# A change to a kernel

A Trainium2 kernel in raw Bass. Each change is traced through the code before it is run; then its result is given, and at the end why.

## The inputs

From the reference program:

~~~python
D_MODEL = 1024
BATCH = 1
SEQ = 1024
DEPTH = 1
SSM_GROUP = 16
SSM_STATE = 64
SSM_WIDTH = D_MODEL // 2
SSM_GROUPS = SSM_WIDTH // SSM_GROUP
HEAD_DIM = 64
ATTN_PATTERNS = ((128, 1), (512, 4), (2048, 16))
N_PATTERNS = len(ATTN_PATTERNS)
HEADS_PER_PATTERN = (D_MODEL // 2) // HEAD_DIM
N_ATTN_HEADS = N_PATTERNS * HEADS_PER_PATTERN
ATTN_WIDTH = N_ATTN_HEADS * HEAD_DIM
ATTN_OUT = HEADS_PER_PATTERN * HEAD_DIM
BLOCK = 128
N_IN = SSM_WIDTH + 3 * ATTN_WIDTH + 2 * D_MODEL
D_FF = 2816
CONV_WIDTH = 3
EPS = 1e-6
kernel_name = "hybrid_s5_dilated_attn_convffn"
_drawn_inputs = setup_inputs
def setup_inputs(seed: int = 0) -> dict:
    key = jax.random.key(seed)
    ks = jax.random.split(key, 24)
    f32 = jnp.float32
    def nrm(k, shape, scale):
        return jax.random.normal(k, shape, f32) * scale
    gp = (DEPTH, SSM_GROUPS, SSM_STATE)
    return {
        'x': nrm(ks[0], (BATCH, SEQ, D_MODEL), 1.0),
        'norm_mix_g': 1.0 + nrm(ks[1], (DEPTH, D_MODEL), 0.02),
        'w_in': nrm(ks[2], (DEPTH, D_MODEL, N_IN), D_MODEL ** -0.5),
        'ssm_lambda_re': -0.5 * jnp.exp(nrm(ks[3], gp, 0.05)),
        'ssm_lambda_im': jnp.broadcast_to(jnp.pi * jnp.arange(SSM_STATE, dtype=f32), gp) + nrm(ks[4], gp, 0.01),
        'ssm_log_dt': jax.random.uniform(ks[5], (DEPTH, SSM_GROUPS), f32, math.log(1e-3), math.log(1e-1)),
        'ssm_b_re': nrm(ks[6], (DEPTH, SSM_GROUPS, SSM_STATE, SSM_GROUP), (2 * SSM_GROUP) ** -0.5),
        'ssm_b_im': nrm(ks[7], (DEPTH, SSM_GROUPS, SSM_STATE, SSM_GROUP), (2 * SSM_GROUP) ** -0.5),
        'ssm_c_re': nrm(ks[8], (DEPTH, SSM_GROUPS, SSM_GROUP, SSM_STATE), SSM_STATE ** -0.5),
        'ssm_c_im': nrm(ks[9], (DEPTH, SSM_GROUPS, SSM_GROUP, SSM_STATE), SSM_STATE ** -0.5),
        'ssm_d': nrm(ks[10], (DEPTH, SSM_WIDTH), 1.0),
        'glu_w_val': nrm(ks[11], (DEPTH, SSM_WIDTH, D_MODEL), SSM_WIDTH ** -0.5),
        'glu_w_gate': nrm(ks[12], (DEPTH, SSM_WIDTH, D_MODEL), SSM_WIDTH ** -0.5),
        'q_norm_g': 1.0 + nrm(ks[13], (DEPTH, HEAD_DIM), 0.02),
        'k_norm_g': 1.0 + nrm(ks[14], (DEPTH, HEAD_DIM), 0.02),
        'w_attn_up': nrm(ks[15], (DEPTH, ATTN_OUT, D_MODEL), ATTN_OUT ** -0.5),
        'w_out': nrm(ks[16], (DEPTH, D_MODEL, D_MODEL), D_MODEL ** -0.5),
        'norm_ffn_g': 1.0 + nrm(ks[17], (DEPTH, D_MODEL), 0.02),
        'ffn_w_gate': nrm(ks[18], (DEPTH, D_MODEL, D_FF), D_MODEL ** -0.5),
        'ffn_w_up': nrm(ks[19], (DEPTH, D_MODEL, D_FF), D_MODEL ** -0.5),
        'ffn_conv_w': nrm(ks[20], (DEPTH, CONV_WIDTH, D_FF), CONV_WIDTH ** -0.5),
        'ffn_conv_b': nrm(ks[21], (DEPTH, D_FF), 0.01),
        'ffn_w_down': nrm(ks[22], (DEPTH, D_FF, D_MODEL), D_FF ** -0.5),
    }
def setup_inputs(seed=0):
    import zlib
    import numpy as np
    out = dict(_drawn_inputs(seed))
    spreads = {}
    factors = {'norm_mix_g': 6.747,
     'ssm_lambda_re': 8.0,
     'ssm_lambda_im': 2.804,
     'ssm_log_dt': 2.904,
     'ssm_b_re': 3.929,
     'ssm_b_im': 3.977,
     'ssm_c_re': 3.93,
     'ssm_c_im': 4.009,
     'q_norm_g': 8.0,
     'k_norm_g': 8.0,
     'norm_ffn_g': 3.701,
     'ffn_conv_b': 8.0}
    for name, (base, spread) in spreads.items():
        noise = np.random.default_rng([zlib.crc32(name.encode()), seed]).standard_normal(out[name].shape)
        drawn = base * np.exp(spread * noise) if base else spread * noise
        out[name] = __import__('jax').numpy.asarray(drawn.astype(out[name].dtype))
    for name, factor in factors.items():
        out[name] = (out[name] * factor).astype(out[name].dtype)
    return out
~~~

## The kernel

This version passes the check below. Parts that the changes do not touch are left out, as marked.

~~~python
from contextlib import ExitStack
import numpy as np
import concourse.bass as bass
from concourse import mybir
F32 = mybir.dt.float32
F32R = mybir.dt.float32r
ALU = mybir.AluOpType
ACT = mybir.ActivationFunctionType
P = 128
T = 1024
D = 1024
KC = D // P
HT = 512
DH = 64
HEADS = 8
HP = HEADS // 2
DIL = (1, 4, 16)
# ... lines 18 to 65 left out
def bass_hybrid_block(nc, xT, wblocks, wup, masks, consts, gmix, gffn, gqk, lam, bmat, cmat, dsk, cw, smallc, out):
    ctx = ExitStack()
    with ctx:
# ... lines 69 to 84 left out
        ident, blk_ones, ones = cst_s[:, 0], cst_s[:, 1], cst_s[:, 2]
# ... lines 86 to 133 left out
        with ExitStack() as s:
            sb = tensors(s)
            qkv_t = [[sb(f"{x}{g}", [P, T]) for x in ("qn", "kn", "vv")] for g in range(2)]
            sp = sb("sp", [P, 4, 2, 256])
            ptr = sb("ptr", [P, 2, HT])
            vt = sb("vt", [P, T])
            qkv_t.append([sb(f"{x}2", [P, T]) for x in ("qn", "kn", "vv")])
            qn, kn = ([t[i] for t in qkv_t] for i in range(2))
            vv = [t[2][:].rearrange("p (c d) -> p c d", d=P) for t in qkv_t]
# ... lines 143 to 150 left out
        with ExitStack() as s:
# ... lines 152 to 157 left out
            sd = sb("sd", [P, 2, 2, 8])
            utmp = sb("utmp", [P, CH, NCH])
            seed_t = sb("seed_t", [P, T])
            st_t = sb("st_t", [P, P])
# ... lines 162 to 248 left out
        negm, den = sd[:, 0], sd[:, 1]
        LAST = 3 * HP - 1
        bank = [ctx.enter_context(nc.psum_tensor(f"bank{i}", [P, HT], F32)) for i in range(8)]
        b_proj, b_nb, b_s, b_t, b_o = bank[0:2], bank[2], bank[3:5], bank[5], bank[6:8]
# ... lines 253 to 263 left out
        pev, sq_done, ss_done, rn_done, nrm_done = (sem(x) for x in ("pev", "sq_done", "ss_done", "rn_done", "nrm_done"))
        vt_done, vev_done = sem("vt_done"), sem("vev_done")
        s_done, smx_done, exp_done, t_done, tev, pv_done = (sem(x) for x in ("s_done", "smx_done", "exp_done", "t_done", "tev", "pv_done"))
        mask_in = [sem(f"mask_in{g}") for g in range(NPAT)]
        st_copied, st_out, new_in, wgt_in, wgt_exp, wgt_done, wgt_out = (
            sem(x) for x in ("st_copied", "st_out", "new_in", "wgt_in", "wgt_exp", "wgt_done", "wgt_out"))
        o_raw = sem("o_raw")
        mt_done, d_read, ab_in, merged = (sem(x) for x in ("mt_done", "d_read", "ab_in", "merged"))
# ... lines 272 to 283 left out
        t2_done, kt_ev, ln_done = sem("t2_done"), sem("kt_ev"), sem("ln_done")
# ... lines 285 to 312 left out
            return {I_A11: w[:, 0, 0:HT], I_A12: w[:, 0, HT:], "A21": w[:, 1, 0:HT], I_A22: w[:, 1, HT:],
                    I_S1: st[:, S_1], I_S2: st[:, S_2], I_S4: st[:, S_4], I_S3: st[:, S_3]}
        def conv_w(f2, p):
            return cws[:].rearrange("p (a b) c -> p b a c", b=2)[:, p, f2, :]
        def dbank(q, m):
            return bank[(3, 4, 5, 6) [m] if q % 2 == 0 else (7, 0, 1, 2)[m]][:]
        def down_weight(t):
            q, c = divmod(t, NK)
            if q in (M_1, M_2, M_4):
                rows = wblocks[116 + c + (NK if q != M_1 else 0)]
            else:
                rows = wsum_scr[0 if q in (M_6, M_7) else 1, c]
            return half(rows, 1 if q in (M_4, M_7, M_5) else 0)
        def b_part(c, k, h):
            return half(ff[:, c + NK * k, :], h)
        def down_act(t):
            q, c = divmod(t, NK)
            return b_part(c, *{M_1: (0, 0), M_2: (1, 0), M_6: (0, 0), M_7: (0, 1), M_5: (0, 1), M_4: (1, 0), M_3: (1, 1)}[q])
        def x1_part(d, m, h):
            return half((x1a, x1b)[d][:, m, :], h)
        def half(ap, h):
            return ap[:, h * HT:(h + 1) * HT]
        def by_residue(ap, g, h):
            dil = DIL[g]
            n = T // dil
            return ap.rearrange("p (r i) -> p i r", r=dil)[:, h * n // 2:(h + 1) * n // 2, :]
        def natural(ap, g, h):
            dil = DIL[g]
            v = ap.rearrange("p (i r) -> p r i", r=dil)
            return half(ap, h).rearrange("p (r i) -> p r i", r=1) if dil == 1 else v[:, h * dil // 2:(h + 1) * dil // 2, :]
        def in_chunk(ap, g):
            return ap[0:2 * KC].rearrange("p (r k) -> p k r", r=DIL[g])
        def by_token(ap, g):
            return ap[0:2 * KC].rearrange("p (k r) -> p k r", r=DIL[g])
        def merge_no(hp, ag):
            return 2 * hp + ag - 1
        def split2(ap, g):
            dil = DIL[g]
# ... lines 351 to 356 stand in the diff
                b = B_ALOOP + 10 * hp
                slot(3 * hp + 1, 1, b, 3 * hp, 0, hp)
                slot(3 * hp + 2, 2, b + 3, 3 * hp + 1, 1, hp)
                ublock(hp, b + 6)
                slot(3 * hp + 3, 0, b + 7, 3 * hp + 2, 2, hp)
            last = 3 * (HP - 1)
            slot(last + 1, 1, B_AEND, last, 0, HP - 1)
            slot(last + 2, 2, B_AEND + 3, last + 1, 1, HP - 1)
            slot(None, None, None, last + 2, 2, HP - 1)
        block = ctx.enter_context(nc.Block())
        @block.sync
        def _(sp_):
            def load(n, src, par, cols=1024, first=False):
                if not first:
                    sp_.wait_ge(lo_done, n - 1)
                sp_.dma_start(raw[par][:, 0:cols], src).then_inc(loaded[par], 16)
            sp_.dma_start(lam_s[:], lam).then_inc(lam_in, 16)
            sp_.dma_start(small[:], smallc).then_inc(small_in, 16)
            sp_.dma_start(gm[:], gmix).then_inc(gm_in, 16)
            for k in range(KC):
                if k < 2:
                    load(k, wblocks[k], k, first=True)
                sp_.dma_start(x0[:, k, :], xT[k]).then_inc(x_in[k], 16)
            for g in range(NPAT):
                sp_.dma_start(mask[g][:], masks[g, 0]).then_inc(mask_in[g], 16)
            load(2, wblocks[2], 0)
            def save_u(hp):
                sp_.wait_ge(pev, 20 * hp + 20)
                sp_.dma_start(u_scr.rearrange("(q c) t -> q c t", c=P)[hp],
                              utmp[:].rearrange("p j k -> p (j k)")).then_inc(u_out, 16)
            def load_bc(it):
                sp_.dma_start(b_in[:], bmat.rearrange("p a (b g) c -> b p a g c", g=GB)[it]).then_inc(bc_in, 16)
                sp_.dma_start(c_in[:], cmat.rearrange("p a (b g) c -> b p a g c", g=GB)[it]).then_inc(bc_in, 16)
            def load_uu(it):
                for n in range(CH):
                    sp_.dma_start(uu[GC * n:GC * (n + 1)],
                                  u_scr.rearrange("(b g c) (j k) -> j b c g k", g=GB, c=GC, k=NCH)[CH - 1 - n, it]).then_inc(u_in, 16)
            def load_rt(it):
# ... lines 395 to 397 left out
            def spread(a, hp, ag):
                sp_.wait_ge(st_copied, a + 1)
                if a:
                    sp_.wait_ge(new_in, 64 * a)
                sp_.dma_start(stat_scr.rearrange("i x (s q) -> (i x s) q", q=P), st_t[0:32, :]).then_inc(st_out, 16)
# ... lines 403 to 412 left out
            def weights(m):
# ... lines 414 to 419 left out
                for x in range(2):
                    sp_.dma_start(ab[DH * x:DH * (x + 1)], wgt_scr[:, x].unsqueeze(0).broadcast_to([DH, 2, T])).then_inc(ab_in, 16)
# ... lines 422 to 450 left out
            sp_.wait_ge(pv_done, 8 * 11)
# ... lines 452 to 457 left out
            sp_.wait_ge(nrm_done, 4 * 12)
# ... lines 459 to 584 left out
            def load_ff(g, rows, h=None):
                for f in rows:
                    x, y = ff[:, f, :], ff_scr[f]
                    if h is not None:
# ... lines 589 to 644 left out
        def _(pool):
# ... lines 646 to 658 left out
            def ssm_powers():
# ... lines 660 to 666 left out
                for u in range(2):
                    r, g = slice(NST * u, NST * (u + 1)), slice(NGROUP // 2 * u, NGROUP // 2 * (u + 1))
# ... lines 669 to 692 left out
            def ssm_signs():
                for dst, src, f in ((g_b, ei, -1.0), (g_c, ei, sgn), (g_d, er, -1.0)):
                    last = pool.tensor_scalar(dst[:].rearrange("p g n -> p n g"), src[:], f, None, ALU.mult)
# ... lines 696 to 720 left out
            def c_table(it, dst, x, y, lo_, n, done):
# ... lines 722 to 724 left out
                chain.link(pool.tensor_tensor(dst[:], cr, c0, ALU.mult))
                chain.link(pool.tensor_tensor(ttmp[:, :, 0:n], ci, c1, ALU.mult))
                chain.link(pool.tensor_tensor(dst[:], dst[:], ttmp[:, :, 0:n], ALU.add))
# ... lines 728 to 732 left out
            def qk_scale(n, g, b, gi):
                pool.wait_ge(rn_done, 4 * n + gi + 1)
                pool.wait_ge(pev, 2 * (b + gi // 2) + gi % 2 + 1)
                dst = by_residue((qn if gi < 2 else kn)[g][:, :], g, gi % 2)
                src = rn[:, gi % 2, :].rearrange("p (i r) -> p i r", r=DIL[g])
                pool.tensor_tensor(dst, dst, src, ALU.mult).then_inc(nrm_done, 1)
# ... lines 739 to 759 left out
            def rescale(a, ag, hp, h):
                nm = natural(num[:, :], ag, h)
                if ag == 1:
                    pool.wait_ge(d_read, 2 * a + 1)
# ... lines 764 to 767 left out
            def weigh(a, ag, hp, h):
                nm = natural(num[:, :], ag, h)
                pool.wait_ge(d_read, 2 * a + h + 2)
                pool.tensor_tensor(nm, nm, split2(t_num[:, h, :], ag), ALU.add).then_inc(merged, 1)
            def slot(n, g, b, a, ag, hp):
                par0 = {0: 0, 1: 1, 2: 0}.get(g)
                for j in range(12):
                    if n is not None and j % 4 == 0:
                        k = j // 4 + 1
                        lo(b + k, (par0 + k) % 2)
                    if n is not None and j in (4, 6, 8, 10):
# ... lines 779 to 791 left out
                    if n is None and j == 0:
# ... lines 793 to 795 left out
                    if n is None and j == 4:
                        lo(B_E1 + 1, 1)
                if n is None:
# ... lines 799 to 885 left out
        def _(pe):
# ... lines 887 to 898 left out
            def sum_squares(n, gi):
                pe.wait_ge(sql_done, 4 * n + gi + 1)
                nc.tensor.matmul(b_nb[:], ones_r[:], sqh[:, gi % 2, :], start=True, stop=False)
                nc.tensor.matmul(b_nb[:], ones_r[:], sql[:], start=False, stop=True).then_inc(ss_done, 1)
            def first():
                pe.wait_ge(cst_in, 16)
                for i in range(NWARM):
                    nc.tensor.matmul(b_o[1][:, 0:2 * P], ident, cst_s[:, 1:3], start=True, stop=True)
                for k in range(KC + LAG):
# ... lines 908 to 918 left out
                    if c >= 0:
                        for h in range(2):
                            last = mm3(b_s[h][:], 1, cols, [c], hhi, hlo, h, c == 0, c == KC - 1)
                            if c == KC - 1:
                                last.then_inc(groups, 1)
                    if k == KC - 1:
                        pe.wait_ge(xadd_done, KC - 1)
                        for h, bk in enumerate((b_t, b_nb)):
# ... lines 927 to 929 left out
                for i in range(4):
                    h, part = i // 2, i % 2
                    last = mm3(b_o[h][:], 0, cols, range(4 * part, 4 * part + 4), hhi, hlo, h, part == 0, part == 1)
                    if part:
                        last.then_inc(groups, 1)
                    if i:
                        pe.wait_ge(ln_done, i)
                    sum_squares(0, i)
            def ublock(hp, n):
                ready(n)
                for h in range(2):
                    pe.wait_ge(pev, 2 * n + h - 1)
                    mm3(b_proj[h][:], 1, cols, range(KC), hhi, hlo, h, True, True).then_inc(groups, 1)
            def quarter(n, par, i):
                h, part = i // 2, i % 2
                if part == 0:
                    if h == 0:
                        ready(n)
                    pe.wait_ge(pev, 2 * n + h - 1)
                last = mm3(b_proj[h][:], par, cols, range(4 * part, 4 * part + 4), hhi, hlo, h, part == 0, part == 1)
                if part == 1:
                    last.then_inc(groups, 1)
            def slot(n, g, b, a, ag, hp):
                par0 = {0: 0, 1: 1, 2: 0}.get(g)
                for j in range(12):
                    if n is None and j < 4:
                        quarter(B_U3, 1, j)
                    if n is None and j in GB0_STEPS:
                        quarter(B_E1, 0, GB0_STEPS.index(j))
                    if n is not None:
                        blk, h, part = j // 4, j // 2 % 2, j % 2
                        if part == 0:
                            if h == 0:
                                ready(b + blk)
                            pe.wait_ge(pev, 2 * (b + blk) + h - 1)
                        last = mm3(b_proj[h][:], (par0 + blk) % 2, cols, range(4 * part, 4 * part + 4), hhi, hlo, h,
                                   part == 0, part == 1)
                        if part == 1:
                            last.then_inc(groups, 1)
# ... lines 969 to 976 stand in the diff
                                pe.wait_ge(vev_done, 2 * a + 1)
                            for c in range(4):
                                last = nc.tensor.transpose(b_nb[:, c * P:(c + 1) * P], vt[:, (4 * j + c) * P:(4 * j + c + 1) * P], ident)
                            last.then_inc(vt_done, 1)
                    if n is not None and j in (3, 5, 7, 9):
# ... lines 982 to 1035 stand in the diff
            def tables(it, first=False):
                pe.wait_ge(tb_done, it + 1)
                if not first:
                    pe.wait_ge(y_ev, 2 * it)
                for sub in range(2):
                    for q4 in range(4):
                        gl = 4 * sub + q4
                        last = nc.tensor.transpose(bank[4 + sub][:, q4 * P:(q4 + 1) * P], tb[:, gl].rearrange("p n c -> p (n c)"), ident)
                    last.then_inc(tr_done, 1)
            def taps(it):
                pe.wait_ge(gt_done, it + 1)
                for sub in range(2):
                    for q4 in range(4):
                        gl = 4 * sub + q4
                        last = nc.tensor.matmul(bank[6 + sub][0:GC, q4 * P:(q4 + 1) * P], tb[:, gl, 0, :],
                                                gg[:, gl, 0:CH].rearrange("p n c -> p (n c)"), start=True, stop=True)
                last.then_inc(kt_done, 1)
            def chunk_inputs(it):
                pe.wait_ge(w1_done, 2 * it + 2)
                pe.wait_ge(kt_ev, it + 1)
                pe.wait_ge(u_in, 16 * CH * (it + 1))
                for sub in range(2):
                    for q4 in range(4):
                        gl = 4 * sub + q4
                        nc.tensor.matmul(bank[4 + 2 * sub][:, q4 * P:(q4 + 1) * P], w1[:, gl], uu[:, gl], start=True, stop=True)
                        last = nc.tensor.matmul(bank[5 + 2 * sub][:, q4 * P:(q4 + 1) * P], w1p[:, gl], uu[:, gl], start=True, stop=True)
                    last.then_inc(v_done, 1)
            def chunk_outputs(it):
                pe.wait_ge(state_done, it + 1)
                pe.wait_ge(m_in, 16 * CH * (it + 1))
                pe.wait_ge(gp_done, it + 1)
                for sub in range(2):
                    for q4 in range(4):
                        gl = 4 * sub + q4
                        ps = bank[4 + sub][:, q4 * P:(q4 + 1) * P]
                        nc.tensor.matmul(ps, mm_[:, gl], uu[:, gl], start=True, stop=False)
                        nc.tensor.matmul(ps, gg[:, gl, 1:].rearrange("p n c -> p (n c)"), ww[:, gl], start=False, stop=False)
                        last = nc.tensor.matmul(ps, gp[:, gl].rearrange("p n c -> p (n c)"), wt[:, gl], start=False, stop=True)
                    last.then_inc(y_done, 1)
            def gate(m, par, h, part, bk=None):
                if part == 0 and not bk:
                    pe.wait_ge(gpre, 2 * m + h - 1)
                last = mm3((bk or bank[h])[:], par, cols, range(4 * part, 4 * part + 4), hhi, hlo, h, part == 0, part == 1)
                if part:
                    last.then_inc(groups, 1)
            def up(m, par, h):
                pe.wait_ge(zb_done, 2 * m + h + 1)
                mm3(bank[2 + h][:], par, cols, range(HP), ohi, olo, h, True, True).then_inc(groups, 1)
            def e1(it, outputs=False):
                for p in range(2):
                    m, n = 2 * it + p, B_E1 + 4 * it + 2 * p
                    ready(n)
                    gate(m, 0, 0, 0)
                    if p == 0:
                        if outputs:
                            chunk_outputs(it - 1)
                        tables(it)
                    gate(m, 0, 0, 1)
                    gate(m, 0, 1, 0)
                    if p == 0:
                        taps(it)
                    gate(m, 0, 1, 1)
                    (chunk_inputs, chunk_outputs)[p](it)
                    ready(n + 1)
# ... lines 1100 to 1106 stand in the diff
            tables(0, first=True)
            gate(1, 1, 1, 0)
            gate(1, 1, 1, 1)
            pe.wait_ge(o_raw, 2)
            taps(0)
            chunk_inputs(0)
            ready(B_E1 + 2)
            for k in range(HP):
                pe.wait_ge(osplit, k + 1)
                for h in range(2):
                    if k == 0:
                        pe.wait_ge(zb_done, h + 1)
                        if h:
                            pe.wait_ge(gpre, 2 * 1 + 1)
                    last = mm3(bank[2 + h][:], 0, cols, [k], ohi, olo, h, k == 0, k == HP - 1)
                    if k == HP - 1:
                        last.then_inc(groups, 1)
            ready(B_E1 + 3)
            up(1, 1, 0)
            up(1, 1, 1)
            e1(1, outputs=True)
            e1(2)
            e1(3)
            for m in range(KC):
                ready(B_E2 + m)
                for h in range(2):
                    pe.wait_ge(gpre, 2 * KC + 2 * m + h - 1)
                    mm3(bank[h][:], m % 2, cols, range(KC), hhi, hlo, h, True, True).then_inc(groups, 1)
            pe.wait_ge(zb_done, 2 * KC + 2)
            for m in range(KC):
                ready(B_VG + m)
                for w in range(2):
                    for h in range(2):
                        pe.wait_ge(t2_done, 2 * m + h + 1)
                        for k in range(HP):
                            if m == w == h == 0:
                                pe.wait_ge(ysplit, k + 1)
                            last = mm3(bank[2 + 2 * w + h][:], m % 2, lambda k: (4 * w + k) * P, [k], yhi, ylo, h, k == 0, k == HP - 1)
# ... lines 1145 to 1196 left out
            def product(i, u, x):
                pe.wait_ge(lo_p, SLOTS * u + i)
                a, b = piece[i]
                for c in range(KC // 2):
                    r = slice(c * P, (c + 1) * P)
# ... lines 1202 to 1238 left out
            def down_free(q, m):
                if q == M_1 and m == 1:
                    pe.wait_ge(copied, NU)
                elif q == M_1 and m == 2:
                    pe.wait_ge(cdone, SUMS * (NU - 1) + N_G0)
                elif q == M_1 and m == 3:
                    pe.wait_ge(cdone, SUMS * (NU - 1) + N_U2)
                elif q == M_2 and m == 0:
                    pe.wait_ge(ff_done, 2 * NF + 4)
                elif q == M_3:
                    pe.wait_ge(down_snap, m + 1)
                elif q > M_3:
                    pe.wait_ge(down_read, 4 * (q - M_6) + m + 1)
            def down_tile_mm(t, m):
                q, c = divmod(t, NK)
                r, ps = slice(m * P, (m + 1) * P), dbank(q, m)
# ... lines 1255 to 1278 left out
        def _(act):
# ... lines 1280 to 1292 left out
            for k in range(KC):
                act.wait_ge(x_in[k], 16)
                act.activation(hhi[:, k, :], x0[:, k, :], ACT.Copy, scale=gm[:, k:k + 1]).then_inc(hhi_done, 1)
# ... lines 1296 to 1300 left out
            for dst, src in ((gf, gffn), (dsk_s, dsk)):
                act.dma_start(dst[:], src).then_inc(const_in, 16)
# ... lines 1303 to 1308 left out
            def square(n, g, b, gi):
                act.wait_ge(pev, 2 * (b + gi // 2) + gi % 2 + 1)
                if gi >= 2:
                    act.wait_ge(ss_done, 4 * n + gi - 1)
                x = by_residue((qn if gi < 2 else kn)[g][:, :], g, gi % 2)
                act.activation(sqh[:, gi % 2, :].rearrange("p (i r) -> p i r", r=DIL[g]), x, ACT.Square)
                act.activation(sq[:, gi % 2, :].rearrange("p (i r) -> p i r", r=DIL[g]), x, ACT.Square).then_inc(sq_done, 1)
            def rnorm(n, gi, free):
                act.wait_ge(ss_done, 4 * n + gi + 1)
                if free:
                    act.wait_ge(nrm_done, 4 * n + gi - 1)
                act.activation(rn[:, gi % 2, :], b_nb[:], ACT.Ln, scale=1.0 / DH, bias=epsc).then_inc(ln_done, 1)
                act.wait_ge(ln_done, 4 * n + gi + 1)
                if gi >= 2:
                    act.activation(rn[:, gi % 2, :], rn[:, gi % 2, :], ACT.Exp, scale=-0.5).then_inc(rn_done, 1)
                    return
                act.activation(rn[:, gi % 2, :], rn[:, gi % 2, :], ACT.Exp, scale=-0.5).then_inc(rq_done, 1)
                act.wait_ge(rq_done, 2 * n + gi + 1)
                act.activation(rn[:, gi % 2, :], rn[:, gi % 2, :], ACT.Copy, scale=gq[:, 0:1]).then_inc(rn_done, 1)
            def first():
                act.wait_ge(gqk_done, 1)
                for n in range(1, 9):
                    last = act.activation(mg[:, n], pr[:, 1], ACT.Exp, scale=float(n))
                last.then_inc(prep_a, 1)
                rms(rs0, (b_t, b_nb), 0)
                square(0, 0, 0, 0)
                for gi in range(4):
                    if gi < 3:
                        square(0, 0, 0, gi + 1)
                    rnorm(0, gi, gi >= 2)
            def ublock(hp, n):
                pass
            def weights_exp(hp, ag):
                act.wait_ge(wgt_in, merge_no(hp, ag) + 1)
                act.activation(wgt[0:2 * KC], wgt[0:2 * KC], ACT.Exp).then_inc(wgt_exp, 1)
            def slot(n, g, b, a, ag, hp):
                for j in range(12):
                    if a and ag != 1 and j == 0:
# ... lines 1347 to 1362 stand in the diff
                        act.wait_ge(smx_done, 4 * a + j // 2 + 1)
                        for s_ in (j, j + 1):
                            s0 = keys(ag, s_)
                            for x in range(2):
                                last = act.activation(sp[:, s_ % 4, x, s0:], sp[:, s_ % 4, x, s0:], ACT.Exp,
                                                      bias=negm[:, x, s_:s_ + 1], accum_out=den[:, x, s_:s_ + 1])
                            last.then_inc(exp_done, 1)
                    if a is not None and j == 8 and hp < HP - 1:
                        act.dma_start(mask[ag][:], masks[ag, hp + 1]).then_inc(mask_in[ag], 16)
                    if n is None and j in (9, 11):
                        h = j // 11
                        act.wait_ge(pv_done, 8 * a + 4 * h + 4)
                        act.wait_ge(merged, 2 * merge_no(hp, ag) + h + 1)
                        act.activation(t_num[:, h, :], b_o[h][:], ACT.Copy).then_inc(o_raw, 1)
                if n is None:
                    weights_exp(hp, ag)
            stage_a(act, first, slot, ublock)
            def sigmoid_b(it, p, h):
                act.wait_ge(gpre, 4 * it + 2 * p + h + 1)
                act.activation(half(zb[p][:], h), half(zb[p][:], h), ACT.Sigmoid).then_inc(sg_done, 1)
            def e1(it, first=False, last=False):
                if first:
                    act.wait_ge(u_out, 16 * HP + 1)
                else:
                    act.wait_ge(y_out, 16 * CH * it)
                for sub in range(2):
                    act.wait_ge(tr_done, 2 * it + sub + 1)
                    v = bank[4 + sub][:].rearrange("p (g s) -> p g s", s=P)
                    r = slice(4 * sub, 4 * sub + 4)
                    act.activation(w1[:, r], v, ACT.Copy)
                    act.activation(w1p[:, r, 0:NST], v[:, :, NST:], ACT.Copy)
                    act.activation(w1p[:, r, NST:], v[:, :, 0:NST], ACT.Copy, scale=-1.0).then_inc(w1_done, 1)
                if not first:
                    sigmoid_b(it, 0, 0)
                act.wait_ge(kt_done, it + 1)
                act.activation(kt[:, 0:4], bank[6][0:GC, :].rearrange("p (g s) -> p g s", s=P), ACT.Copy)
                act.activation(kt[:, 4:8], bank[7][0:GC, :].rearrange("p (g s) -> p g s", s=P), ACT.Copy).then_inc(kt_ev, 1)
                if not first:
# ... lines 1401 to 1412 left out
                for h in range(2):
# ... lines 1414 to 1417 left out
                    for sub in range(2):
                        act.wait_ge(y_done, 2 * it + sub + 1)
                        act.activation(w1p[:, 4 * sub:4 * sub + 4], bank[4 + sub][:].rearrange("p (g s) -> p g s", s=P),
                                       ACT.Copy).then_inc(y_ev, 1)
# ... lines 1422 to 1425 left out
            def o_hi(q):
                act.wait_ge(*((o_in[q], 16) if q < HP - 1 else (merged, 4 * HP + 2)))
                act.activation(ohi[:, q, :], o_st[:, q % 2, :] if q < HP - 1 else num[:], ACT.Copy).then_inc(ohi_done, 1)
# ... lines 1429 to 1437 left out
            for q in range(HP):
# ... lines 1439 to 1444 left out
                act.activation(yhi[:, q, :], gt[:, q % 2, :], ACT.Copy).then_inc(ysplit_hi, 1)
            def z_hi(k):
                act.wait_ge(z_done, 2 * k + 4)
                act.activation(hhi[:, k, :], zt[:, k, :], ACT.Copy).then_inc(zs_hi, 1)
# ... lines 1449 to 1461 left out
            for k in range(KC):
                act.wait_ge(x1_done, 2 * k + 2 + 4)
                act.activation(quarter_of(k, 0), x1[:, k % XR, :].rearrange("p (h t) -> p h t", h=2), ACT.Copy,
# ... lines 1465 to 1469 left out
            def t_scale(c):
                act.wait_ge(t_in[c % 2], 32 * (c // 2 + 1))
                for i in range(2):
                    x = tbuf[c % 2][:, i, :]
                    last = act.activation(x, x, ACT.Copy, scale=gf[:, c + 4 * i:c + 4 * i + 1])
                last.then_inc(tsc_done, 1)
            def t_hi(c):
                act.wait_ge(groups, G_G)
                act.wait_ge(tadd_done, c + 1)
                act.activation(thi[:, :, c, :], tbuf[c % 2][:].rearrange("p i (h t) -> p (i h) t", h=2), ACT.Copy).then_inc(thi_done, 1)
# ... lines 1480 to 1486 left out
            def cast(i, u_par):
                act.activation(piece[i][0], weights(u_par)[i], ACT.Copy).then_inc(hi_p, 1)
            def copy(dst, i):
                act.activation(dst, pbank(i), ACT.Copy).then_inc(copied, 1)
            def down_weight_hi(t):
# ... lines 1492 to 1494 left out
                act.activation(dwhi[:, t % RING, :], dw_raw[:, t % RING, :], ACT.Copy).then_inc(dw_hi, 1)
            def down_act_hi(t):
# ... lines 1497 to 1504 left out
                act.activation(dahi[:, t % RING, :], down_act(t), ACT.Copy).then_inc(da_hi, 1)
            def snap(m):
                act.wait_ge(*((down_tile, m + 1) if m < 3 else (down_used, NK)))
                act.activation(s17[:, m, :], dbank(M_1, m), ACT.Copy).then_inc(down_snap, 1)
# ... lines 1509 to 1581 left out
        def _(dve):
# ... lines 1583 to 1586 left out
            def hi(n, par, cols=1024, need=None):
                dve.wait_ge(loaded[par], 16 * ring_use(n, par))
                if need is not None:
# ... lines 1590 to 1595 left out
            dve.sem_inc(d_read, 1)
# ... lines 1597 to 1622 left out
            V.tensor_scalar(gq[:, 0:1], gq[:, 0:1], gq[:, 1:2], DH ** -0.5, ALU.mult, ALU.mult).then_inc(gqk_done, 1)
# ... lines 1624 to 1672 left out
            def merge_psum(a, ag, hp, h):
                dve.wait_ge(pv_done, 8 * a + 4 * h + 4)
                if ag == 0:
                    if h == 0:
                        dve.wait_ge(pool_dma, 16 * (hp + 1))
                    V.tensor_copy(natural(num[:, :], ag, h), split2(b_o[h][:], ag)).then_inc(d_read, 1)
# ... lines 1679 to 1686 left out
                TT(weighed, weighed if a == LAST else split2(b_o[h][:], ag), natural(ab[:, 1, :], ag, h), ALU.mult).then_inc(d_read, 1)
# ... lines 1688 to 1692 left out
            def evict(g, b, gi, ps):
                dve.wait_ge(groups, 2 * (b + gi // 2) + gi % 2 + 1)
                dst = (qn[g], kn[g], vt)[gi // 2]
                src, rs = (x.rearrange("p (i r) -> p i r", r=DIL[g]) for x in (ps[:], half(rs0[:], gi % 2)))
                TT(by_residue(dst[:, :], g, gi % 2), src, rs, ALU.mult).then_inc(pev, 1)
            def square_lo(n, gi):
                dve.wait_ge(sq_done, 4 * n + gi + 1)
                if n or gi:
                    dve.wait_ge(ss_done, 4 * n + gi)
                TT(sql[:], sq[:, gi % 2, :], sqh[:, gi % 2, :].bitcast(F32), ALU.subtract).then_inc(sql_done, 1)
            def first():
                dve.wait_ge(cst_in, 16)
                V.tensor_copy(ones_r[:], blk_ones).then_inc(ones_done, 1)
                dve.wait_ge(rs_done, 2)
                evict(0, 0, 0, b_proj[0])
                evict(0, 0, 1, b_proj[1])
                hi(3, 1, need=4)
                evict(0, 0, 2, b_s[0])
                evict(0, 0, 3, b_s[1])
                square_lo(0, 0)
                evict(0, 0, 4, b_o[0])
                square_lo(0, 1)
                square_lo(0, 2)
                evict(0, 0, 5, b_o[1])
                square_lo(0, 3)
                dve.wait_ge(const_in, 16 * 2)
            def slot(n, g, b, a, ag, hp):
                par0 = {0: 0, 1: 1, 2: 0}.get(g)
                for j in range(12):
                    if n is not None and j % 4 == 0 and (j or a is None):
                        k = j // 4
                        hi(b + k + 1, (par0 + k + 1) % 2, need=2 * (b + k))
                    if n is not None and a is not None and j == 1:
                        evict(g, b, 0, b_proj[0])
                    if n is not None and j in (2, 4, 6, 8):
                        square_lo(n, j // 2 - 1)
                    if a is not None and j < 2:
                        dve.wait_ge(vt_done, 2 * a + j + 1)
                        V.tensor_copy(vv[ag][:, 4 * j:4 * j + 4, :].rearrange("p c d -> p (c d)"), b_nb[:]).then_inc(vev_done, 1)
                    if a and ag != 1 and j == 0:
                        merge_max(a - 1, (ag + 2) % 3, hp - (ag == 0))
                    if a is not None and j in (0, 2, 4, 6):
                        if j == 0:
                            dve.wait_ge(mask_in[ag], 16 * (hp + 1))
# ... lines 1737 to 1742 stand in the diff
                            s0 = keys(ag, s_)
                            for x in range(2):
                                last = V.tensor_tensor_reduce(out=sp[:, s_ % 4, x, s0:], in0=b_s[x][:, 256 * (s_ % 2) + s0:256 * (s_ % 2) + 256],
                                                              in1=mask[ag][:, x, s0:], scale=1.0, scalar=-3e38, op0=ALU.add, op1=ALU.max,
                                                              accum_out=mx[:, s_ % 2, x:x + 1])
                        link(last)
                        V.tensor_scalar(negm[:, :, j:j + 2].rearrange("p x s -> p s x"), mx[:], -1.0, None, ALU.mult).then_inc(smx_done, 1)
                    if a and ag != 1 and j == 0:
                        merge_sum(a - 1, (ag + 2) % 3, hp - (ag == 0))
                    if n is not None and j % 2 and (j > 1 or a is None):
                        evict(g, b, j // 2, b_proj[j // 2 % 2])
                    if n is not None and a is not None and j == 1:
                        hi(b + 1, (par0 + 1) % 2, need=2 * b)
                    if a and j in (3, 5):
                        merge_psum(a - 1, (ag + 2) % 3, hp - (ag == 0), j // 5)
                    if n is None and j == 0:
                        hi(B_E1, 0, need=2 * B_U3)
                    if n is None and j in (2, 4):
                        evict_u(hp, B_U3, j // 2 - 1)
                    if n is None and j == 4:
                        hi(B_E1 + 1, 1, need=2 * B_E1)
                    if g == 2 and j == 11 and hp < HP - 1:
                        hi(b + 4, 0, need=2 * (b + 3))
                    if n is None and j == 11:
                        merge_max(a, ag, hp)
                        merge_sum(a, ag, hp)
                    if n is None and j >= 10:
                        gate_in(0, 0, j - 10)
                if n is None:
                    hi(B_E1 + 2, 0, HT, need=2 * (B_E1 + 1))
                    for q in range(HP - 1):
                        if q == 2:
                            gate_in(0, 1, 0, bank[3])
                            for h in range(2):
                                merge_psum(a, ag, hp, h)
                            gate_in(0, 1, 1)
                            hi(B_E1 + 3, 1, HT, need=2 * (B_E1 + 2))
                        dve.wait_ge(ohi_done, q + 1)
# ... lines 1781 to 1793 left out
            def rotate(it, subs=range(2)):
                dve.wait_ge(rt_in, 32 * (it + 1))
                for sub in subs:
                    dve.wait_ge(v_done, 2 * it + sub + 1)
                    r = slice(4 * sub, 4 * sub + 4)
# ... lines 1799 to 2032 left out
            def scaled(dst, src, d, h, m):
                if m == 0:
                    dve.wait_ge(x1r_in[2 * d + h], 16 + 64)
                dve.wait_ge(down_read, 16 if src is s_2 else 12)
                link(TT(dst[:, m, :], src[:, m, :], half(rs1[:], h), ALU.mult))
                link(TT(dst[:, m, :], dst[:, m, :], x1_part(d, m, h), ALU.add))
# ... lines 2039 to 2113 left out
def kernel(**inputs):
# ... lines 2115 to 2118 left out
    aw = NPAT * HEADS * DH
# ... lines 2120 to 2147 left out
    blk = np.kron(np.eye(2, dtype=np.float32), np.ones((DH, DH), np.float32))
# ... lines 2149 to 2175 left out
~~~

## The check

Each version is built for the chip and then run in the instruction-level simulator with its race detector on. The run must end, and the outputs must be finite and agree with the reference within bounds. A version can fail by a data race, a semaphore race, a deadlock, NaN or inf, wrong values, a read of memory that it has not written, or a refusal by the build. The simulator fills memory that was never written with NaN and refuses most reads of bytes that still belong to an earlier tile.

## Change 1, to the kernel above

~~~diff
--- before.py
+++ after.py
@@ -351,6 +351,8 @@
             return ap.rearrange("p (r i) -> p r i", r=1 if dil == 1 else dil // 2)
         def keys(g, s):
             return 0 if (g == 0 and s > 0) or (g == 1 and s % 2) else P
+        def pt_bank(s):
+            return b_t if s % 2 == 0 else b_nb if s < 4 else b_s[1]
         def stage_a(eng, first, slot, ublock):
             first()
             for hp in range(HP - 1):
@@ -969,8 +971,6 @@
                     if a is not None:
                         if j in (0, 1):
                             if j == 0:
-                                if a:
-                                    pe.wait_ge(st_copied, a)
                                 pe.wait_ge(ln_done, 4 * a + 4)
                                 pe.wait_ge(pev, vgroups(ag, hp))
                             else:
@@ -982,54 +982,80 @@
                         gi = (j - 3) // 2
                         if gi == 0:
                             pe.wait_ge(vev_done, 2 * a + 2)
-                        elif gi == 3:
-                            pe.wait_ge(st_copied, a + 1)
                         else:
                             pe.wait_ge(ln_done, 4 * n + gi)
+                            if gi < 3:
+                                pe.wait_ge(tev, 8 * a + 2 * gi)
                         sum_squares(n, gi)
                     if a is not None:
+                        if j == 6:
+                            p_times_v(a, ag, 0)
+                        if j in (4, 6):
+                            p_transposed(n, a, ag, j - 4)
                         if j in (0, 2, 4, 6):
-                            if j == 0:
-                                pe.wait_ge(nrm_done, 4 * a + 4)
-                            else:
-                                pe.wait_ge(smx_done, 4 * a + j // 2)
-                            for s_ in (j, j + 1):
-                                s0 = keys(ag, s_)
-                                for x in range(2):
-                                    r = slice(DH * x, DH * (x + 1))
-                                    last = nc.tensor.matmul(b_s[x][:, 256 * (s_ % 2) + s0:256 * (s_ % 2) + 256],
-                                                            qn[ag][r, s_ * P:(s_ + 1) * P],
-                                                            kn[ag][r, (s_ - 1) * P + s0:(s_ + 1) * P], start=True, stop=True)
-                            last.then_inc(s_done, 1)
-                        if j in (4, 6, 8, 10):
-                            for s_ in (j - 4, j - 3):
-                                if s_ == 0:
-                                    pe.wait_ge(vev_done, 2 * a + 2)
-                                if a and s_ % 4 == 0:
-                                    pe.wait_ge(d_read, 2 * a + s_ // 4)
-                                pe.wait_ge(tev, 8 * a + s_ + 1)
-                                k0 = keys(ag, s_) // P
-                                for x in range(2):
-                                    r = slice(DH * x, DH * (x + 1))
-                                    for kb in range(k0, 2):
-                                        c = (2 * x + kb) * P
-                                        last = nc.tensor.matmul(b_o[s_ // 4][r, (s_ % 4) * P:(s_ % 4 + 1) * P], vv[ag][:, s_ - 1 + kb, r],
-                                                                ptr[:, s_ % 2, c:c + P], start=kb == k0, stop=kb == 1)
-                                last.then_inc(pv_done, 1)
-                        if 2 <= j < 10:
-                            s_ = j - 2
-                            pe.wait_ge(exp_done, 8 * a + s_ + 1)
-                            if a or s_:
-                                pe.wait_ge(tev, 8 * a + s_)
-                            for x in range(2):
-                                for kb in range(keys(ag, s_) // P, 2):
-                                    c = (2 * x + kb) * P
-                                    last = nc.tensor.transpose(b_t[:, c:c + P], sp[:, s_ % 4, x, kb * P:(kb + 1) * P], ident)
-                            last.then_inc(t_done, 1)
-                    if a is not None and j == 8:
-                        pe.wait_ge(exp_done, 8 * a + 8)
-                        pe.wait_ge(ln_done, 4 * n + 3 if n is not None else 48)
-                        nc.tensor.transpose(b_nb[0:32, 0:P], sd[:].rearrange("p i x s -> p (i x s)"), ident).then_inc(mt_done, 1)
+                            scores(a, ag, j)
+                        if j in (4, 6):
+                            if j == 6:
+                                p_times_v(a, ag, 1)
+                            p_transposed(n, a, ag, j - 3)
+                        if j in (8, 10):
+                            p_times_v(a, ag, j - 6)
+                            p_transposed(n, a, ag, j - 4)
+                            p_times_v(a, ag, j - 5)
+                            p_transposed(n, a, ag, j - 3)
+                        if j == 8:
+                            pe.wait_ge(exp_done, 8 * a + 8)
+                            nc.tensor.transpose(b_s[0][0:32, 0:P], sd[:].rearrange("p i x s -> p (i x s)"), ident).then_inc(mt_done, 1)
+                        if j == 11:
+                            p_times_v(a, ag, 6)
+                            p_times_v(a, ag, 7)
+            def scores(a, ag, j):
+                if j == 0:
+                    pe.wait_ge(nrm_done, 4 * a + 4)
+                    if a:
+                        pe.wait_ge(st_copied, a)
+                        pe.wait_ge(tev, 8 * a)
+                else:
+                    pe.wait_ge(smx_done, 4 * a + j // 2)
+                for s_ in (j, j + 1):
+                    s0 = keys(ag, s_)
+                    for x in range(2):
+                        r = slice(DH * x, DH * (x + 1))
+                        last = nc.tensor.matmul(b_s[x][:, 256 * (s_ % 2) + s0:256 * (s_ % 2) + 256],
+                                                qn[ag][r, s_ * P:(s_ + 1) * P],
+                                                kn[ag][r, (s_ - 1) * P + s0:(s_ + 1) * P], start=True, stop=True)
+                last.then_inc(s_done, 1)
+            def p_transposed(n, a, ag, s_):
+                pe.wait_ge(exp_done, 8 * a + s_ + 1)
+                if s_ == 1:
+                    pe.wait_ge(vev_done, 2 * a + 2)
+                if s_ in (1, 3) and n is not None:
+                    pe.wait_ge(ln_done, 4 * n + s_ // 2 + 1)
+                elif s_ == 5:
+                    pe.wait_ge(smx_done, 4 * a + 4)
+                if s_ > 1:
+                    pe.wait_ge(tev, 8 * a + s_ - 1)
+                elif a and s_ == 0:
+                    pe.wait_ge(tev, 8 * a)
+                for x in range(2):
+                    for kb in range(keys(ag, s_) // P, 2):
+                        c = (2 * x + kb) * P
+                        last = nc.tensor.transpose(pt_bank(s_)[:, c:c + P], sp[:, s_ % 4, x, kb * P:(kb + 1) * P], ident)
+                last.then_inc(t_done, 1)
+            def p_times_v(a, ag, s_):
+                if s_ == 0:
+                    pe.wait_ge(vev_done, 2 * a + 2)
+                if a and s_ % 4 == 0:
+                    pe.wait_ge(d_read, 2 * a + s_ // 4)
+                pe.wait_ge(tev, 8 * a + s_ + 1)
+                k0 = keys(ag, s_) // P
+                for x in range(2):
+                    r = slice(DH * x, DH * (x + 1))
+                    for kb in range(k0, 2):
+                        c = (2 * x + kb) * P
+                        last = nc.tensor.matmul(b_o[s_ // 4][r, (s_ % 4) * P:(s_ % 4 + 1) * P], vv[ag][:, s_ - 1 + kb, r],
+                                                ptr[:, s_ % 2, c:c + P], start=kb == k0, stop=kb == 1)
+                last.then_inc(pv_done, 1)
             def vgroups(ag, hp):
                 return 20 * hp + {0: 6, 1: 12, 2: 18}[ag]
             stage_a(pe, first, slot, ublock)
@@ -1100,7 +1126,7 @@
                     up(m, 1, 0)
                     up(m, 1, 1)
             ready(B_E1 + 1)
-            pe.wait_ge(smx_done, 4 * 12)
+            pe.wait_ge(st_copied, 12)
             gate(1, 1, 0, 0, bank[3])
             gate(1, 1, 0, 1, bank[3])
             pe.wait_ge(tev, 8 * 12)
@@ -1347,16 +1373,16 @@
                         weights_exp(hp - (ag == 0), (ag + 2) % 3)
                     if n is not None and j % 2 and j < 8:
                         square(n, g, b, j // 2)
-                    if a is not None and 2 <= j < 10:
-                        s_ = j - 2
-                        act.wait_ge(t_done, 8 * a + s_ + 1)
-                        src, dst = (x.rearrange("p (h q) -> p h q", h=2)[:, :, keys(ag, s_):] for x in (b_t[:], ptr[:, s_ % 2, :]))
-                        act.activation(dst, src, ACT.Copy).then_inc(tev, 1)
+                    if a is not None and j in (4, 6, 8, 10):
+                        for s_ in (j - 4, j - 3):
+                            act.wait_ge(t_done, 8 * a + s_ + 1)
+                            src, dst = (x.rearrange("p (h q) -> p h q", h=2)[:, :, keys(ag, s_):] for x in (pt_bank(s_)[:], ptr[:, s_ % 2, :]))
+                            act.activation(dst, src, ACT.Copy).then_inc(tev, 1)
                     if a is not None and j == 8:
                         act.wait_ge(mt_done, a + 1)
                         if a:
                             act.wait_ge(st_out, 16 * a)
-                        act.activation(st_t[0:32, :], b_nb[0:32, 0:P], ACT.Copy).then_inc(st_copied, 1)
+                        act.activation(st_t[0:32, :], b_s[0][0:32, 0:P], ACT.Copy).then_inc(st_copied, 1)
                     if n is not None and j in (3, 5, 7, 9):
                         rnorm(n, (j - 3) // 2, True)
                     if a is not None and j in (0, 2, 4, 6):
@@ -1737,6 +1763,8 @@
                             if a:
                                 dve.wait_ge(mt_done, a)
                         dve.wait_ge(s_done, 4 * a + j // 2 + 1)
+                        if j > 2:
+                            dve.wait_ge(t_done, 8 * a + j - 2)
                         dve.sem_inc(waits, 1)
                         dve.wait_ge(h_lo, KC)
                         for s_ in (j, j + 1):
~~~

### Trace

1. The hunks, in order.
 - Helper `pt_bank(s)`: even s to `b_t` (bank 5), s=1,3 to `b_nb` (bank 2), s=5,7 to `b_s[1]` (bank 4).
 - PE `slot`, j=0: `wait_ge(st_copied, a)` goes from before the V transposes.
 - PE `sum_squares` waits: gi=3 loses `st_copied` and takes `ln_done`; gi=1,2 gain `tev` at 8a+2 and 8a+4.
 - PE scores, P transposes and P·V move into `scores`, `p_transposed` and `p_times_v`, in a new order. The `sd` transpose goes to `b_s[0][0:32, 0:P]`.
 - PE tail: `smx_done 48` becomes `st_copied 12` before the gate into bank 3.
 - ACT: the copies to `ptr` come in pairs at j=4,6,8,10 from `pt_bank`; `st_t` is copied from `b_s[0]`.
 - DVE: for j=4,6 a wait `t_done >= 8a+j-2`.

2. PE order in a slot, with T(s) the transpose, PV(s) the product, S(j) the scores and Q(gi) the sum of squares:
 - j0: V transposes, S0. j1: V transposes. j2: S2. j3: Q0.
 - j4: T0, S4, T1. j5: Q1.
 - j6: PV0, T2, S6, PV1, T3. j7: Q2.
 - j8: PV2, T4, PV3, T5, sd transpose. j9: Q3.
 - j10: PV4, T6, PV5, T7. j11: PV6, PV7.
 Eight `t_done`, eight `pv_done` and four `s_done` per slot, as the constants expect.

3. Bank 2, shared by V, Q and T1/T3. Q0 waits `vev_done 2a+2`. T1 waits `ln_done 4n+1`, the Ln that read Q0. Q1 waits `ln_done 4n+1` and `tev 8a+2`, the copy of T1. T3 waits `ln_done 4n+2`; Q2 waits `ln_done 4n+2` and `tev 8a+4`. Q3 waits `ln_done 4n+3`, and T3 was already copied by Q2's wait. The next slot's V transposes wait `ln_done 4a+4` with a equal to the old n. Is the removed `st_copied` missed there? The sd transpose no longer uses bank 2, so nothing remains for it to guard. With n=None, T1 waits `vev_done 2a+2` and T3 `tev 8a+2`; no Q exists.

4. Bank 5: T0 waits `tev 8a` when a>0, T2 `8a+1`, T4 `8a+3`, T6 `8a+5`. Each is exactly the copy of the previous even s: copy s raises the count to 8a+s+1, and T(s) asks 8a+s-1. For a=0, T0 asks for `exp_done 1`, which ACT raises after its `rms(rs0, (b_t, b_nb), 0)` in `first`; rms's reads precede on ACT, and `rs0` is consumed through `rs_done`, `pev` and `nrm_done 4` before the scores even start.

5. Bank 4: T5 waits `smx_done 4a+4`, so DVE has finished with S6's output there; T7 waits `tev 8a+6`. The next slot's S0 waits `tev 8(a+1)` in its own numbering (`8 * a`), the copy of T7. Bank 3: the sd transpose waits `exp_done 8a+8`, and exp of s=6,7 waits `smx_done 4a+4`, so DVE's reads of `b_s[0]` are over. Next S0 waits `st_copied, a`. No two engines are left together on either bank.

6. `ptr[:, s_ % 2]` overwrite: copy s needs PV(s-2) complete. T2 follows PV0, T3 follows PV1, T4 follows PV2, T5 follows PV3, T6 follows PV4, T7 follows PV5. The next T0 and T1 follow PV6 and PV7. The Trainium skill's TensorE page states that matmuls start and complete in program order, so `t_done` carries the product too.

7. `sp[:, s_ % 4]` overwrite by DVE: s=4,5 land in slots 0,1, read by T0,T1. S4 now precedes T1, so `s_done 4a+3` alone covers T0 only. The added wait at j=4 is `t_done 8a+2`, covering T1; at j=6 it is 8a+4, covering T3. In the next slot j=0 rewrites slots 0,1 (T4,T5) and j=2 slots 2,3 (T6,T7); both transposes precede S0 on PE. Covered.

8. Does the new DVE wait close a circle? DVE j=4 needs T1. T1 needs `exp_done 8a+2` (ACT j0) and `ln_done 4n+1` (ACT j3). That Ln needs Q0 (PE j3), which needs `sql_done` from DVE j2 and `sq_done` from ACT j1. S4, before T1, needs `smx_done 4a+2` from DVE j2. All precede DVE j4's score work. ACT j=4 copies first, needing T1, then exponentiates s=4,5 after DVE j4.
 Middle: Q1 needs `sql_done 4n+2`, given by `square_lo` early in DVE j4, and `tev 8a+2`. PE's T3 needs `ln_done 4n+2` from ACT j5, whose rnorm needs Q1; ACT j5's square needs evict at DVE j5, from the projection PE issues at j5 before Q1. DVE j6 needs T3 and S6; S6 needs only `smx_done 4a+3`. ACT j6 copies after T3. Q2 then has `tev 8a+4`.
 Last: T5 and the sd transpose need DVE j6 and ACT j6. ACT j8 needs T5 and `mt_done a+1`, both in PE j8. PV6/PV7 at j11 need ACT j10, which needs T7 at PE j10. No circle.

9. The merges: `p_times_v` keeps `d_read` 2a and 2a+1; DVE supplies them at j=3 and 5, which need `pv_done` 8(a-1)+4 and 8(a-1)+8, both from the previous slot. In the final slot ACT j=9 asks `pv_done 8a+4`, given by PV3 at PE j8; ACT j=11 asks `8a+8`, from PV7 after ACT j10. PE j11 waits nothing beyond that.

10. PE tail: the gate writes bank 3 after `st_copied 12`, the last ACT read of it. `tables(0)` writes banks 4 and 5 after `tev 96`, covering T7 in bank 4 and T6 in bank 5. Later writes of bank 2 follow the same wait; T3 was copied by then. Banks 6 and 7 follow `o_raw 2`.

11. Operands: each T writes columns `(2x+kb)*P` for kb from `keys//P`, and the ACT copy reads `[:, :, keys:]` of each 256-column half, the same columns. All are fp32 in one 2 KiB bank. `sd` gives 4·8=32 rows, as `st_t[0:32]` reads. Transposes into banks 2, 3 and 4 cut no accumulation: Q's two matmuls are adjacent, and each score is one start-stop matmul. `p_transposed` and the others are defined before `stage_a` calls `slot`. Pool's hidden slot lines are left out and give no ground either way.

12. The riskiest new access is DVE rewriting `sp` slot 1 while T1 reads it; `dve.wait_ge(t_done, 8 * a + j - 2)` closes it. The bank 2 sharing is closed by the paired `tev` and `ln_done` waits. No value changes and no unordered access was found. The forecast is that the version passes.

Verdict before the run: it passes the check (chance of passing: 90 in 100).

### Result

The version passed the check.

## Why change 1 passed

A near version failed with a data race:

~~~text
RaceCondition: Single-core race (core 0)
WRITE(sp) without proper synchronization with prior op READ(sp) which is PE instruction #247, but this WRITE is only synchronized with PE instructions through #246.
Prior Instruction I-2658 :  PE Matmult wait:S[ln_done]>=5 out=[dt.float32@bank2_set:[[512, 128], [1, 128]]] in=[dt.float32@cst_s_set:[[384, 128], [1, 128]], dt.float32@sp_set+512:[[2048, 128], [1, 128]]] start_tensor_calc=True stop_tensor_calc=True is_transpose=True tile_size=(128, 128) tile_position=(0, 0) 
[cut]
~~~

From that version to this one:

~~~diff
--- before.py
+++ after.py
@@ -1764,4 +1764,6 @@
                                 dve.wait_ge(mt_done, a)
                         dve.wait_ge(s_done, 4 * a + j // 2 + 1)
+                        if j > 2:
+                            dve.wait_ge(t_done, 8 * a + j - 2)
                         dve.sem_inc(waits, 1)
                         dve.wait_ge(h_lo, KC)
~~~

The weakest point is the reuse of `sp[:, s_ % 4]`. DVE writes four slots in turn, so s=4,5 overwrite slots 0,1, the inputs of the transposes for s=0,1. In the new PE order at j=4, `scores(a, ag, j)` comes before `p_transposed(n, a, ag, j - 3)`. The count `s_done` 4a+3 therefore covers the s=0 transpose and not the s=1 transpose. At j=6 it likewise covers s=2 and not s=3.

The near version had only that wait. Its message names a PE transpose with `wait:S[ln_done]>=5`, output in bank 2 and input `sp_set+512`. One slot is 2·256 = 512 elements, so this is slot 1. The value 5 is 4n+1 with n=1, so it is s=1 in slot a=0. The WRITE was ordered only through PE instruction #246, and the read is #247; #246 is likely the last s=4,5 score matmul.

The lines that differ, `if j > 2:` and `dve.wait_ge(t_done, 8 * a + j - 2)`, ask for 8a+2 at j=4 and 8a+4 at j=6, the s=1 and s=3 transposes. In the next slot all eight transposes precede the first scores. The rule, that a write must be ordered after the last read of its bytes, comes from the message; the counts come from the code.

The trace in hindsight. The forecast was right. Step 7 decided it: it found that `s_done 4a+3` "covers T0 only" and matched 8a+2 and 8a+4 to T1 and T3, which is the near version's fault and its cure. Step 8 then showed that the added wait closes no circle, since T1 and T3 depend on DVE work issued earlier. One sentence of step 4 is inexact: T0 asks for `tev` 8a, which is the copy of s=7 of the previous slot, while the copy of its previous even s, s=6, gives 8a-1. The wait is one count stronger than the formula 8a+s-1 says, so the step's conclusion stands. The result settles for the simulator the doubts over banks 2 to 5, `ptr`, the merge counts and the tail. Step 11 left the hidden Pool lines open, and the verdict did not rest on them. The chip was not run.

To carry over. When reordering puts score matmuls ahead of a transpose that reads a ring buffer, recount which read the writer's old semaphore value still covers, and check that any added wait depends only on work issued earlier.
